# A change to a kernel

A Trainium2 kernel in raw Bass. Each change is traced through the code before it is run; then its result is given, and at the end why.

## The inputs

From the reference program:

~~~python
D_MODEL = 1024
BATCH = 1
SEQ = 1024
DEPTH = 1
POOL_WINDOWS = (2, 4, 8, 16)
POOL_GROUPS = len(POOL_WINDOWS)
POOL_WIDTH = D_MODEL
POOL_GROUP_DIM = POOL_WIDTH // POOL_GROUPS
SSM_EXPAND = 2
SSM_INNER = SSM_EXPAND * D_MODEL
SSM_HEAD_DIM = 64
SSM_HEADS = SSM_INNER // SSM_HEAD_DIM
SSM_GROUPS = 8
SSM_HEADS_PER_GROUP = SSM_HEADS // SSM_GROUPS
SSM_STATE = 128
SSM_CONV = 4
SSM_CHUNK = 128
SSM_CONV_DIM = SSM_INNER + 2 * SSM_GROUPS * SSM_STATE
SSM_NORM_GROUP = SSM_INNER // SSM_GROUPS
N_BRANCHES = 2
SPLITS = (
    POOL_WIDTH,
    POOL_WIDTH + SSM_INNER,
    POOL_WIDTH + SSM_INNER + SSM_CONV_DIM,
    POOL_WIDTH + SSM_INNER + SSM_CONV_DIM + SSM_HEADS,
    POOL_WIDTH + SSM_INNER + SSM_CONV_DIM + SSM_HEADS + D_MODEL,
)
IN_COLS = POOL_WIDTH + SSM_INNER + SSM_CONV_DIM + SSM_HEADS + N_BRANCHES * D_MODEL
PEER_HEADS = 8
PEER_KEYS = 128
PEER_EXPERTS = PEER_KEYS * PEER_KEYS
PEER_QUERY = 256
PEER_HALF = PEER_QUERY // 2
PEER_TOPK = 16
def setup_inputs(seed: int = 0) -> dict:
    key = jax.random.key(seed)
    ks = jax.random.split(key, 20)
    f32 = jnp.float32
    nrm = lambda k, shape, scale: jax.random.normal(k, shape, f32) * scale
    dt0 = jnp.exp(jax.random.uniform(ks[6], (DEPTH, SSM_HEADS), f32)
                  * (math.log(0.1) - math.log(0.001)) + math.log(0.001))
    return {
        "x": nrm(ks[0], (BATCH, SEQ, D_MODEL), 1.0),
        "w_in": nrm(ks[1], (DEPTH, D_MODEL, IN_COLS), D_MODEL ** -0.5),
        "pool_w": nrm(ks[2], (DEPTH, POOL_GROUPS, POOL_GROUP_DIM, POOL_GROUP_DIM), POOL_GROUP_DIM ** -0.5),
        "pool_scale": 1.0 + nrm(ks[3], (DEPTH, POOL_WIDTH), 0.02),
        "conv_w": nrm(ks[4], (DEPTH, SSM_CONV, SSM_CONV_DIM), SSM_CONV ** -0.5),
        "conv_b": nrm(ks[5], (DEPTH, SSM_CONV_DIM), 0.02),
        "dt_bias": dt0 + jnp.log(-jnp.expm1(-dt0)),
        "a_log": jnp.log(jax.random.uniform(ks[7], (DEPTH, SSM_HEADS), f32, 1.0, 16.0)),
        "d_skip": 1.0 + nrm(ks[8], (DEPTH, SSM_HEADS), 0.02),
        "ssm_norm_w": 1.0 + nrm(ks[9], (DEPTH, SSM_INNER), 0.02),
        "ssm_out": nrm(ks[10], (DEPTH, SSM_INNER, D_MODEL), SSM_INNER ** -0.5),
        "w_out": nrm(ks[11], (DEPTH, D_MODEL, D_MODEL), D_MODEL ** -0.5 * DN_BETA),
        "ln1_g": 1.0 + nrm(ks[12], (DEPTH, D_MODEL), 0.02),
        "ln1_b": nrm(ks[13], (DEPTH, D_MODEL), 0.02),
        "w_q": nrm(ks[14], (DEPTH, D_MODEL, PEER_HEADS * PEER_QUERY), D_MODEL ** -0.5),
        "sub_keys": nrm(ks[15], (DEPTH, 2, PEER_KEYS, PEER_HALF), PEER_HALF ** -0.5),
        "expert_u": nrm(ks[16], (DEPTH, PEER_EXPERTS, D_MODEL), D_MODEL ** -0.5),
        "expert_v": nrm(ks[17], (DEPTH, PEER_EXPERTS, D_MODEL), DN_BETA),
        "ln2_g": 1.0 + nrm(ks[18], (DEPTH, D_MODEL), 0.02),
        "ln2_b": nrm(ks[19], (DEPTH, D_MODEL), 0.02),
    }
def setup_inputs(seed=0):
    import zlib
    import numpy as np
    out = dict(_drawn_inputs(seed))
    spreads = {}
    factors = {'pool_scale': 3.237, 'd_skip': 3.517, 'ssm_norm_w': 2.791, 'ln2_g': 2.907, 'ln2_b': 2.842}
    for name, (base, spread) in spreads.items():
        noise = np.random.default_rng([zlib.crc32(name.encode()), seed]).standard_normal(out[name].shape)
        drawn = base * np.exp(spread * noise) if base else spread * noise
        out[name] = __import__('jax').numpy.asarray(drawn.astype(out[name].dtype))
    for name, factor in factors.items():
        out[name] = (out[name] * factor).astype(out[name].dtype)
    return out
~~~

## The kernel

This version passes the check below. Parts that the changes do not touch are left out, as marked.

~~~python
from contextlib import ExitStack
import concourse.bass as bass
from concourse import mybir
ALU = mybir.AluOpType
ACT = mybir.ActivationFunctionType
AX = mybir.AxisListType
F32 = mybir.dt.float32
U32 = mybir.dt.uint32
BF16 = mybir.dt.bfloat16
ds = bass.ds
P = 128
SEQ = 1024
D = 1024
KD = D // P
T = 256
NT = T // P
CHUNK = (1, 1, 2, 2, 2)
NC = len(CHUNK)
TILES = SEQ // P
FIRST = [sum(CHUNK[:c]) for c in range(NC + 1)]
WINDOWS = (2, 4, 8, 16)
HALO = 16
INNER = 2 * D
HEADS = 32
HD = 64
GROUPS = 8
HG = HEADS // GROUPS
GW = HG * HD
TAPS = 4
PH = 8
KEYS = 128
TOPK = 16
UNITS = NT * PH
CANDIDATES = ((1, 0, 0, 8), (1, 1, 0, 4), (0, 0, 2, 6), (0, 1, 2, 2),
              (1, 0, 8, 8), (1, 1, 4, 4), (0, 0, 8, 8), (0, 1, 4, 4), (1, 2, 2, 3), (0, 2, 3, 2), (1, 3, 3, 1))
FIRST_CAND = sum(n for _, _, _, n in CANDIDATES[:4])
NCAND = sum(n for _, _, _, n in CANDIDATES)
ALPHA = 2.0 ** 0.25
EPS = 1e-5
NEG = -1e30
LOWEST = -3.4028234663852886e38
RING = 4
AJ = 4
BA, BC, BW, BD = 8 * AJ, 12, 4, 8
BLOCKS = BA + BC + BW + BD
MA, MC, MW, MD = 12, 8, 4, 8
TA, TW, TD = 12, 4, 8
ROWS = 12
DIAGS = 8
LEAD = 28
PAIRED = 800
GROUP = 4
LEAD2 = 7
WIDE = 10
AHEAD = 5
TILE = PH * TOPK
PAIRS = TILES * TILE
WIDTHS = ((128, 28, 16, 42, 24), (40, 6, 6, 12, 12), (88, 16, 10, 34, 32), (124, 26, 16, 40, 38), (128, 28, 16, 42, 42))
EARLY = 24
BEGIN = [EARLY + sum(map(sum, WIDTHS[1:c])) - (0 if c else sum(WIDTHS[0])) for c in range(NC)]
END = EARLY + sum(map(sum, WIDTHS[1:]))
PA, PC, PW, PD = 32, 7, 16, 42
ATC = AJ * PA
ATW = ATC + 4 * PC
ATD = ATW + PW
EDGES = (0, ATC, ATW, ATD, ATD + PD, ATD + 2 * PD)
def step(c, off):
    stage = max(n for n in range(5) if EDGES[n] <= max(off, 0))
    length = EDGES[stage + 1] - EDGES[stage]
    return BEGIN[c] + sum(WIDTHS[c][:stage]) + (off - EDGES[stage]) * WIDTHS[c][stage] // length
def position(p):
    c = max(c for c in range(NC) if BEGIN[c] <= p)
    at = p - BEGIN[c]
    for stage, width in enumerate(WIDTHS[c]):
        if at < width:
            return c, EDGES[stage] + at * (EDGES[stage + 1] - EDGES[stage]) // width
        at -= width
def step_of_v(q):
    if q >= PAIRED:
        return q + LEAD2
    return min(q + LEAD, PAIRED)
DECAYS = (7, 8, 10, 11)
CONV = (0, 1, 3, 4)
FILL = 3
def made_main(c, m):
    if CHUNK[c] == NT:
        return True
    if m < AJ * MA:
        return m % MA not in DECAYS[2:]
    return not AJ * MA + MC + 2 <= m < AJ * MA + MC + 4
def made_turn(c, m):
    if m < AJ * TA:
        return not (c < FILL and m % TA in CONV or CHUNK[c] < NT and m % TA in (6, 9))
    return CHUNK[c] == NT or not AJ * TA + 2 <= m < AJ * TA + 4
def ordinals(made, n):
    table, total = [], 0
    for c in range(NC):
        table.append([])
        for m in range(n):
            table[c].append(total)
            total += made(c, m)
    return table + [[total]]
MAIN_AT = ordinals(made_main, AJ * MA + MC + MW + MD)
TURN_AT = ordinals(made_turn, AJ * TA + TW + TD)
def where(q):
    tile = q // TILE
    c = max(c for c in range(NC) if FIRST[c] <= tile)
    return c, tile - FIRST[c], q // TOPK - FIRST[c] * PH
def share_of_pe(p):
    if p >= END:
        return 0.6
    c, off = position(p)
    if off < ATC:
        return SHARES[c][0] if off % PA >= 19 else 0.0
    if off < ATW:
        return 0.0
    if off < ATD:
        return SHARES[c][1]
    return SHARES[c][2] if off < ATD + 30 else SHARES[c][3]
SHARES = ((0.0, 0.0, 0.0, 0.0), (0.0, 0.4, 0.75, 1.0), (0.0, 0.4, 0.75, 1.0), (0.4, 0.4, 0.75, 1.0), (0.4, 0.4, 0.75, 1.0))
def assign_rows():
    on_pe, due = [], 0.0
    for q in range(PAIRS):
# ... lines 124 to 128 left out
        elif edge:
            due = min(due, 1.0)
    order, count = [], {True: 0, False: 0}
    at = 0
# ... lines 133 to 146 left out
SETTLE = 6
def spans_of_bank():
    found = []
    for c in range(NC):
# ... lines 151 to 153 left out
        while p < end:
            stop = min(end, (p // TILE + 1) * TILE)
            if stop - p > SETTLE:
                found.append((c, first, p, stop))
# ... lines 158 to 160 left out
BANKED = spans_of_bank()
ON_PE, ORDER, BOTH = assign_rows()
PLACE = {(table, q): n for n, (table, q, _, _) in enumerate(ORDER)}
SCAN_ROWS, ZY_ROWS = 3, 2
GUESTS = SCAN_ROWS + ZY_ROWS
ENTER, LEAVE = 8, 4
def step_of(n):
    table, q, _, _ = ORDER[n]
    return step_of_v(q) if table else q
def guest_span(c, g):
    begin = step(c, ATW if g < SCAN_ROWS else ATD) + ENTER
    return max(begin, 0), BEGIN[c + 1] - LEAVE if c + 1 < NC else PAIRED + 1
def assign_buffers():
    used, place_of, before, entry = {}, [], [], {}
    for n in range(len(ORDER)):
        p = step_of(n)
        free = list(range(ROWS))
        for g in range(GUESTS):
            for c in range(NC):
                begin, end = guest_span(c, g)
                if begin <= p < end:
                    free.append(ROWS + g)
                    front = c
        b = min(free, key=lambda b: used[b][-1] if b in used else b - 1000)
        before.append(used[b][-1] if b in used else None)
        place_of.append((b, len(used.setdefault(b, []))))
        used[b].append(n)
# ... lines 188 to 190 left out
BUFFER_OF, BEFORE, ENTRY, USED = assign_buffers()
def guests_done(c, by_pe, first, last):
    spans = [range(*guest_span(c, g)) for g in range(GUESTS)]
    return max([ORDER[n][3] for g in range(first, last) for n in USED[ROWS + g]
                if step_of(n) in spans[g] and ORDER[n][2] == by_pe], default=0)
PE_ORDER = [q for q in range(PAIRS) if ON_PE[q]]
PE_NUMBER = {q: n for n, q in enumerate(PE_ORDER)}
def build(nc, x, xt, wblocks, wdt, poolw, pscale, convw, convb, dtb, alog, dskip, normw,
          ln1g, ln1b, ln2g, ln2b, subkt, eu, ev, euv, out):
    with ExitStack() as ctx:
        def sb(name, shape, dt=F32):
            return ctx.enter_context(nc.sbuf_tensor(name, shape, dt))
        def pb(name):
            return ctx.enter_context(nc.psum_tensor(name, [P, 512], F32))
        def sem(name):
            return ctx.enter_context(nc.semaphore(name))
        main = pb("main0"), pb("main1")
        turn = pb("turn0"), pb("turn1")
        hbank = ctx.enter_context(nc.psum_tensor("hbank", [P, D], F32))
# ... lines 210 to 214 left out
        wdt_s = sb("wdt_s", [P, KD, HEADS])
        subk = sb("subk", [P, 2, KEYS])
        lng2, lnb2 = sb("lng2", [P, D]), sb("lnb2", [P, D])
        cw = sb("cw", [P, AJ * 4 * 2, TAPS])
# ... lines 219 to 227 left out
        ident_short, mask_short = sb("ident_short", [P, P], BF16), sb("mask_short", [P, P], BF16)
        mask4 = mask_short[:, :].unsqueeze(1).to_broadcast([P, HG, P])
        iota = sb("iota", [P, NCAND])
        pfix = sb("pfix", [P, 4, 16])
# ... lines 232 to 242 left out
        BT, CT = sb("BT", [P, 2, T]), sb("CT", [P, 2, T])
# ... lines 244 to 260 left out
        NTH = NT * HEADS
# ... lines 262 to 268 left out
        late = sb("late", [P, INNER // P * T])
        yT = late[:, :].rearrange("p (k t) -> p k t", k=INNER // P)
        qT = late[:, 0:1024].rearrange("p (b s t) -> p b s t", b=2, s=2)
        ssb = late[:, 1024:2048].rearrange("p (b r n) -> p b r n", b=2, r=4)
        picked = late[:, 2048:2048 + TOPK * NCAND]
        snext = late[:, 3608:3608 + 2 * KEYS].rearrange("p (s n) -> p s n", s=2)
        bm = late[:, 2976:2976 + 128].rearrange("p (u k) -> p u k", u=8)
        posf = late[:, 3104:3104 + 128].rearrange("p (u k) -> p u k", u=8)
        self_ = late[:, 3232:3232 + 128].rearrange("p (u k) -> p u k", u=8)
        bex = late[:, 3360:3360 + 128].rearrange("p (u k) -> p u k", u=8)
        bsum = late[:, 3488:3488 + 8]
        cnext = late[:, 3496:3496 + 2 * NCAND].rearrange("p (s n) -> p s n", s=2)
        mflat = merged[:, :, :].rearrange("p k t -> p (k t)")
        tm = mflat[:, 0:256].rearrange("p (u s k) -> p u s k", u=8, s=2)
        tf = mflat[:, 256:512].rearrange("p (u s k) -> p u s k", u=8, s=2)
        chosen = mflat[:, 0:512].rearrange("p (x u s k) -> p x u s k", x=2, u=8, s=2)
        pairs = mflat[:, 512:512 + 16 * NCAND].rearrange("p (x u n) -> p x u n", x=2, u=8)
        cand, candi = pairs[:, 0, :, :], pairs[:, 1, :, :]
        tmi = sb("tmi", [P, 8, 2, TOPK], U32)
        pos = sb("pos", [P, 8, TOPK], U32)
        hb = [sb(f"hb{b}", [P, NT, D]) for b in range(2)]
        stats, mv = sb("stats", [P, NT, 2, 6]), sb("mv", [P, NT, 2])
        lstd = sb("lstd", [P, NT])
        lrst = sb("lrst", [P, NT])
        idx = [sb(f"idx{b}", [P, UNITS, TOPK], U32) for b in range(2)]
        gate = [sb(f"gate{b}", [P, UNITS, TOPK]) for b in range(2)]
        hdot, hgel, hact = (sb(n, [P, 2, TOPK]) for n in ("hdot", "hgel", "hact"))
# ... lines 296 to 303 left out
        BOTHS = len(both)
# ... lines 305 to 346 left out
        BANKS = 2
        TURNED = 10
        STATE = 1
        NCONST = 10
        def spread(ap, n):
            s = list(ap.shape)
            return ap.unsqueeze(len(s)).to_broadcast(s + [n])
        def heads(table, t, j, gg):
            return table[:, ds(t * HEADS + j * 2 * HG + gg * HG, HG)]
        def weave(slots, front, per_slot=1, after=0, rest=True):
            for n, _ in enumerate(slots):
                if n >= after:
                    for _ in range(per_slot):
                        next(front, None)
            if rest:
                for _ in front:
                    pass
        def mains(c, m):
            return MAIN_AT[c + m // len(MAIN_AT[0])][m % len(MAIN_AT[0])]
        def turns(c, m):
            return TURN_AT[c + m // len(TURN_AT[0])][m % len(TURN_AT[0])]
        def scans(c, j, s):
            return 2 * AJ * FIRST[c] + 2 * CHUNK[c] * j + s
        def emptied(eng, c, m):
            eng.wait_ge(main_free, mains(c, m) + BANKS)
        def unturned(eng, c, m):
            eng.wait_ge(turn_free, turns(c, m) + BANKS)
        def conv_tile(n):
            return (xs[:, 0:2, :], xs[:, 2:4, :], BT, CT)[n]
        def place(c, x):
            return lambda off: step(c, x + off)
        def row(table, q):
            if q >= PAIRED:
                n = q - PAIRED
                return both[n % BOTHS][:, table * D:(table + 1) * D], both_ready[n % BOTHS], (n // BOTHS + 1) * 16
            r, turns_ = BUFFER_OF[PLACE[table, q]]
            return rows[r], row_ready[r], (turns_ + 1) * 16
        def number(table, q):
            if q >= PAIRED:
                return BOTH[q - PAIRED][2]
            return ORDER[PLACE[table, q]][3]
        def groups_before(q):
            return q // TOPK if q < PAIRED else PAIRED // TOPK + (q - PAIRED) // GROUP
        def rows_of_pe(q):
            return sum(ON_PE[:q])
        block = ctx.enter_context(nc.Block())
        @block.sync
        def _(sp):
            def load_blocks(c, b):
                for r in range(RING):
                    sp.wait_ge(block_done, c * BLOCKS + b + r + 1)
                    sp.dma_start(ring[r][:, :, :], wblocks[ds(b + r, 1), :, :].rearrange("o p (k n) -> (o p) k n", k=KD)
                                 ).then_inc(w_ready[r], 16)
                    if c == 0 and b == 0 and r == 1:
                        load_constants()
            def load_constants():
                for dst_, src in ((wdt_s[:, :, :], wdt), (dtb_s[:, :], dtb.to_broadcast([P, HEADS])),
                                  (a_s[:, :], alog.to_broadcast([P, HEADS])), (cw[:, :, :], convw),
                                  (cbias[:, :], convb), (psc[:, :], pscale), (nw[:, :], normw),
                                  (dsk[:, :], dskip), (subk[:, :, :], subkt),
                                  (lng2[:, :], ln2g.to_broadcast([P, D]))):
                    sp.dma_start(dst_, src).then_inc(const_dma, 16)
            def load_xt(c):
                sp.dma_start(xT[:, :, 0:CHUNK[c] * P], xt[:, :, ds(FIRST[c] * P, CHUNK[c] * P)]).then_inc(xt_ready, 16)
            def superchunk(c):
                for j in range(AJ):
                    load_blocks(c, j * 8)
                    if j:
                        sp.wait_ge(turn_ready, turns(c, (j - 1) * TA + 3) + TURNED)
                    elif c:
                        sp.wait_ge(turn_ready, turns(c - 1, 3 * TA + 3) + TURNED)
                    sp.dma_start(pw[:, :, :], poolw[ds(j, 1), :, :, :].rearrange("o p k n -> (o p) k n")
                                 ).then_inc(pw_ready, 16)
                    load_blocks(c, j * 8 + 4)
                for m in range(2):
                    load_blocks(c, BA + m * 4)
                sp.wait_ge(turn_ready, turns(c, AJ * TA) + TURNED)
                sp.dma_start(xres[:, 0:CHUNK[c], :], x[ds(FIRST[c] * P, CHUNK[c] * P), :].rearrange("(t p) d -> p t d", p=P)).then_inc(xres_ready, 16)
                sp.dma_start(lng1, ln1g.to_broadcast([P, D])).then_inc(xres_ready, 16)
                sp.dma_start(lnb1, ln1b.to_broadcast([P, D])).then_inc(xres_ready, 16)
                for m in range(2):
                    load_blocks(c, BA + 8 + m * 4)
                sp.wait_ge(block_done, c * BLOCKS + BA + BC + RING)
            def rest(c):
                for m in range(2):
                    load_blocks(c, BA + 16 + m * 4)
            load_xt(0)
            for c in range(NC - 1):
                superchunk(c)
                load_xt(c + 1)
                rest(c)
            superchunk(NC - 1)
            rest(NC - 1)
        @block.gpsimd
        def _(pool):
            pool.memset(ones[:, :], 1.0).then_inc(const_made, 1)
            pool.memset(mask[:, :], 0.0).then_inc(const_made, 1)
            pool.wait_ge(const_dma, 16 * NCONST)
            pool.memset(ident[:, :], 0.0).then_inc(const_made, 1)
            pool.wait_ge(const_made, 3)
            pool.affine_select(out=ident[:, :], in_=ident[:, :], compare_op=ALU.not_equal, fill=1.0, base=0,
                               pattern=[[1, P]], channel_multiplier=-1).then_inc(const_made, 1)
            pool.affine_select(out=upper[:, :], in_=ones[:, :], compare_op=ALU.is_ge, fill=0.0, base=0,
                               pattern=[[1, P]], channel_multiplier=-1).then_inc(const_made, 1)
            pool.affine_select(out=mask[:, :], in_=mask[:, :], compare_op=ALU.is_ge, fill=NEG, base=0,
                               pattern=[[1, P]], channel_multiplier=-1).then_inc(const_made, 1)
            pool.iota(iota[:, :], pattern=[[1, NCAND]], base=0, channel_multiplier=0,
                      allow_small_or_imprecise_dtypes=True).then_inc(const_made, 1)
            for w in range(4):
                pool.iota(pfix[:, w, :], pattern=[[1, 16]], base=1, channel_multiplier=0,
                          allow_small_or_imprecise_dtypes=True).then_inc(const_made, 1)
            for n, (table, q, _, _) in enumerate(ORDER):
                (c, _, u), k = where(q), q % TOPK
                r, _ = BUFFER_OF[n]
                if table == 0 and k == 0 and u in (0, 4):
                    pool.wait_ge(idx_ready, c * 2 + u // 4 + 1)
                for front, guest in [ENTRY[n]] if n in ENTRY else []:
                    if guest < SCAN_ROWS:
                        pool.wait_ge(pair_merged, (front + 1) * 4)
                        pool.wait_ge(st_ready, 2 * AJ * (FIRST[front] + CHUNK[front]))
                    else:
                        pool.wait_ge(h_ready, FIRST[front] + CHUNK[front])
                if BEFORE[n] is not None:
                    _, _, by_pe, number_ = ORDER[BEFORE[n]]
                    pool.wait_ge(row_free_pe if by_pe else row_free, number_)
                pool.indirect_dma_start(rows[r], None, (eu, ev)[table],
                                        bass.IndirectOffsetOnAxis(ap=idx[c % 2][:, u, k:k + 1], axis=0)
                                        ).then_inc(row_ready[r], 16)
            for n, (q, _, _) in enumerate(BOTH):
                (c, _, u), k = where(q), q % TOPK
                r = n % BOTHS
                if n == 0:
                    pool.wait_ge(block_done, NC * BLOCKS + RING)
                    pool.wait_ge(idx_ready, NC * 2)
                if n == RING + 4:
                    pool.wait_ge(row_free, guests_done(NC - 1, False, SCAN_ROWS, GUESTS))
                    pool.wait_ge(row_free_pe, guests_done(NC - 1, True, SCAN_ROWS, GUESTS))
                if n == WIDE:
                    pool.wait_ge(row_free, sum(not by_pe for _, _, by_pe, _ in ORDER))
                    pool.wait_ge(row_free_pe, sum(by_pe for _, _, by_pe, _ in ORDER))
                if n >= BOTHS:
                    _, by_pe, number_ = BOTH[n - BOTHS]
                    pool.wait_ge(row_free_pe if by_pe else row_free, number_)
                pool.indirect_dma_start(both[r], None, euv,
                                        bass.IndirectOffsetOnAxis(ap=idx[c % 2][:, u, k:k + 1], axis=0)
                                        ).then_inc(both_ready[r], 16)
        @block.tensor
        def _(pe):
            def block_in(c, turns, n):
                pe.wait_ge(w_ready[n % RING], (c * (BLOCKS // RING) + turns + n // RING + 1) * 16)
                return ring[n % RING]
            def bank(c, m, n):
                pe.wait_ge(main_free, mains(c, m + n) + 1)
                return main[mains(c, m + n) % BANKS]
            def turn_bank(c, m, n):
                pe.wait_ge(turn_free, turns(c, m + n) + 1)
                return turn[turns(c, m + n) % BANKS]
            def channels(c, dst_, w, src):
                tc = CHUNK[c] * P
                for ct in range(2):
                    for k in range(KD):
                        last = pe.matmul(dst_[:, ct * tc:(ct + 1) * tc], w[:, k, ct * P:(ct + 1) * P], src[:, k, 0:tc],
                                         start=(k == 0), stop=(k == KD - 1))
                return last
            def tokens(c, dst_, w, src):
                for t in range(CHUNK[c]):
                    for k in range(KD):
                        last = pe.matmul(dst_[:, t * 256:(t + 1) * 256], src[:, k, t * P:(t + 1) * P], w[:, k, :],
                                         start=(k == 0), stop=(k == KD - 1))
                return last
            def dt_product(c):
                pe.wait_ge(xt_ready, (c + 1) * 16)
                pe.wait_ge(st_used, scans(c, 0, 0) + STATE)
                for t in range(CHUNK[c]):
                    for k in range(KD):
                        last = pe.matmul(stbank[:, 256 + t * HEADS:256 + (t + 1) * HEADS], xT[:, k, t * P:(t + 1) * P],
                                         wdt_s[:, k, :], start=(k == 0), stop=(k == KD - 1))
                last.then_inc(dt_proj, 1)
            def dt_sums(c):
                pe.wait_ge(adt_ready, c + 1)
                nth = CHUNK[c] * HEADS
                pe.matmul(stbank[:, 320:320 + nth], upper[:, :], adt[:, 0:nth], start=True, stop=True)
                pe.matmul(stbank[:, 384:384 + nth], ones[:, :], adt[:, 0:nth], start=True, stop=True).then_inc(acum_ready, 1)
            def scan_scores(c, j, s):
                t, gg = s // 2, s % 2
                lbank = bank(c, j * MA, DECAYS[s])
                pe.matmul(lbank[:, :], ident_short[:, :], mask4, start=True, stop=False,
                          skip_group_check=True)
                for h in range(HG):
                    last = pe.matmul(lbank[:, h * P:(h + 1) * P],
                                     adtc[:, t, gg * HG + h:gg * HG + h + 1].to_broadcast([P, P]), upper[:, :],
                                     start=False, stop=(h == HG - 1), skip_group_check=True)
                last.then_inc(l_ready, 1)
# ... lines 540 to 561 left out
            def convolve(c, j, n):
                pe.wait_ge(conv_raw, (c - FILL) * 4 * AJ + j * 4 + n + 1)
                dst_ = turn_bank(c, j * TA, CONV[n])
                tc = CHUNK[c] * P
                for ct in range(2):
                    for k in range(TAPS):
                        last = pe.matmul(dst_[:, ct * tc:(ct + 1) * tc], cdiag[:, ct, k, :], craw[:, n % 2, ct, k:k + tc],
                                         start=(k == 0), stop=(k == TAPS - 1))
                last.then_inc(turn_ready, 1)
# ... lines 571 to 584 left out
            def until(p):
                nonlocal at
                while at < PAIRS and step_of_v(at) < p:
                    if ON_PE[at]:
                        sum_row(at)
                    at += 1
# ... lines 591 to 651 left out
            def front_a3(c, j):
                until(step(c, (j + 1) * PA + 3))
                pe.wait_ge(yn_ready, c * AJ + j + 1)
                for gg in range(2):
                    dst_ = turn_bank(c, j * TA, 10 + gg)
                    for ct in range(2):
                        for t in range(CHUNK[c]):
                            last = pe.transpose(dst_[:, (ct * CHUNK[c] + t) * P:(ct * CHUNK[c] + t + 1) * P],
                                                yg[:, t, gg * GW + ct * P:gg * GW + (ct + 1) * P], ident[:, :])
                    last.then_inc(turn_ready, 1)
# ... lines 662 to 709 left out
                def query(i, hh):
                    w = block_in(c, (BA + BC + BW) // RING + i, hh)
                    dst_ = bank(c, AJ * MA + MC + MW + i * 4, hh)
                    channels(c, dst_, w, hT).then_inc(block_done, 1)
                def score(i, hh):
                    emptied(pe, c, AJ * MA + MC + MW + i * 4 + hh + 1)
                    dst_ = turn_bank(c, AJ * TA + TW + i * 4, hh)
                    for t in range(CHUNK[c]):
                        for side in range(2):
                            n = t * 2 + side
                            last = pe.matmul(dst_[:, n * KEYS:(n + 1) * KEYS], qT[:, hh % 2, side, t * P:(t + 1) * P],
                                             subk[:, side, :], start=True, stop=True)
                    last.then_inc(turn_ready, 1)
# ... lines 723 to 787 left out
        def _(act):
            def filled(c, blocks, m):
                act.wait_ge(block_done, c * BLOCKS + blocks + RING)
                return main[mains(c, m) % BANKS]
            def turned(c, m, n):
                act.wait_ge(turn_ready, turns(c, m + n) + 1 + TURNED)
                return turn[turns(c, m + n) % BANKS]
# ... lines 795 to 809 left out
            def conv_weights(c, j, n):
                if c < FILL:
                    return
                for ct in range(2):
                    for k in range(TAPS):
                        last = act.activation(cdiag[:, ct, k, :], ident[:, :], ACT.Copy,
                                              scale=cw[:, ds(j * 8 + n * 2 + ct, 1), k:k + 1].rearrange("p a b -> p (a b)"))
                last.then_inc(conv_raw, 1)
# ... lines 818 to 859 left out
            def gelu(q, n):
                b, k = q // TOPK % 2, q % TOPK
                if q >= PAIRED:
                    act.wait_ge(dot_done, q + n - PAIRED)
                else:
                    act.wait_ge(row_free, number(0, q + n - 1))
                act.activation(hgel[:, b, k:k + n], hdot[:, b, k:k + n], ACT.Gelu).then_inc(gelu_ready, 1)
            def diagonal(q):
                n, g = PE_NUMBER[q], q // TOPK
                act.wait_ge(hact_ready, groups_before(q) + 1)
                if n >= DIAGS:
                    act.wait_ge(row_free_pe, n - DIAGS + 1)
                act.activation(vdiag[:, n % DIAGS, :], ident[:, :], ACT.Copy,
                               scale=hact[:, g % 2, q % TOPK:q % TOPK + 1]).then_inc(vdiag_ready, 1)
            def tile_std(t):
                act.wait_ge(ln2_var, t + 1)
                act.activation(pstd[:, :], pstd[:, :], ACT.Sqrt).then_inc(ln2_std, 1)
            def tile_out(t):
                act.wait_ge(out_ready, t + 1)
                act.dma_start(out[ds(t * P, P), :], acc[t % 2][:, :]).then_inc(out_done, 16)
# ... lines 880 to 939 left out
            def silu_z(c, j, g):
                nt = CHUNK[c]
                src = filled(c, j * 8 + 7 + g, j * MA + 6 + 3 * g)[:, 0:nt * GW].rearrange("p (t n) -> p t n", t=nt)
                act.activation(zs[:, 0:nt, g * GW:(g + 1) * GW], src, ACT.Silu).then_inc(main_free, 1)
# ... lines 944 to 973 left out
            def decays(c, j, s):
                n = scans(c, j, s)
                act.wait_ge(l_ready, n + 1)
                act.wait_ge(m_done, n + 1)
                t, gg = s // 2, s % 2
                lbank = main[mains(c, j * MA + DECAYS[s]) % BANKS]
                for h in range(HG):
                    last = act.activation(lexp[:, s % 2, h, :], lbank[:, h * P:(h + 1) * P], ACT.Exp,
                                          bias=nacum[:, ds(t * HEADS + j * 2 * HG + gg * HG + h, 1)])
                last.then_inc(main_free, 1)
# ... lines 984 to 1004 left out
            def turned_y(c, j):
                tc = CHUNK[c] * P
                for gg in range(2):
                    src = turned(c, j * TA, 10 + gg)
                    for ct in range(2):
                        k = j * 4 + gg * 2 + ct
                        last = act.activation(yT[:, ds(k, 1), 0:tc], src[:, ct * tc:(ct + 1) * tc].unsqueeze(1), ACT.Copy,
                                              scale=nw[:, ds(k, 1)])
                    last.then_inc(turn_free, 1)
# ... lines 1014 to 1044 left out
            def front_d(c):
                def query(i, hh):
                    tc = CHUNK[c] * P
                    src = filled(c, BA + BC + BW + i * 4 + hh + 1, AJ * MA + MC + MW + i * 4 + hh
                                 )[:, 0:2 * tc].rearrange("p (a t) -> p a t", a=2)
                    act.copy(qT[:, hh % 2, :, 0:tc], src).then_inc(main_free, 1)
                def score(i, hh):
                    n = 2 * CHUNK[c]
                    src = turned(c, AJ * TA + TW + i * 4, hh)[:, 0:n * KEYS].rearrange("p (a n) -> p a n", a=n)
                    act.wait_ge(topk_done, c * PH + i * 4 + hh + 1)
                    act.copy(ssb[:, hh % 2, 0:n, :], src).then_inc(turn_free, 1)
                def exps(i):
                    act.wait_ge(sm_in, c * 2 + i + 1)
                    all_ = bex[:, 0:4 * CHUNK[c], :]
                    act.activation(all_, all_, ACT.Exp).then_inc(sm_exp, 1)
# ... lines 1060 to 1103 left out
                exps(1)
            act.dma_start(lnb2[:, :], ln2b.to_broadcast([P, D])).then_inc(out_done, 16)
            act.sem_inc(main_free, BANKS)
            act.sem_inc(turn_free, BANKS)
# ... lines 1108 to 1122 left out
        def _(dve):
            def front_dt(c):
# ... lines 1125 to 1133 left out
                dve.drain()
                dve.tensor_tensor(e, v, u, ALU.min).then_inc(dt_abs, 1)
                yield
                dve.wait_ge(dt_exp, c + 1)
                dve.tensor_scalar(u, e, 1.0, None, ALU.add).then_inc(dt_u, 1)
                dve.drain()
                dve.tensor_scalar(dt, u, -1.0, None, ALU.add)
# ... lines 1141 to 1152 left out
                dve.tensor_tensor(ad.rearrange("p (t h) -> p t h", t=nt), dt.rearrange("p (t h) -> p t h", t=nt),
                                  a_s[:, :].unsqueeze(1).to_broadcast([P, nt, HEADS]), ALU.mult).then_inc(adt_ready, 1)
                yield
                dve.wait_ge(acum_ready, c + 1)
                dve.tensor_scalar(na, stbank[:, 320:320 + nth], -1.0, None, ALU.mult)
                dve.drain()
                dve.tensor_tensor(de, stbank[:, 384:384 + nth], na, ALU.add).then_inc(dec_in, 1)
                yield
                dve.wait_ge(dec_ready, c + 1)
                dve.tensor_tensor(de, de, dt, ALU.mult)
                dve.drain()
            def pooling(c, j, first):
# ... lines 1165 to 1168 left out
                E = HALO + tc
                src, dst_, reach = praw, psa, 1
                for w in range(j + 1):
                    lo = 2 * reach - 1
                    dve.tensor_tensor(dst_[:, :, lo:E], src[:, :, lo:E], src[:, :, lo - reach:E - reach], ALU.add)
                    dve.drain()
                    if w < j:
# ... lines 1176 to 1178 left out
                if first:
                    start = 16
                    fixed = yt1[:, 0:32].rearrange("p (a t) -> p a t", a=2)
                    dve.tensor_tensor(fixed, dst_[:, :, HALO:HALO + 16],
                                      pfix[:, j, :].unsqueeze(1).to_broadcast([P, 2, 16]), ALU.mult)
                    dve.drain()
                    dve.scalar_tensor_tensor(out=pooled[:, :, 0:16], in0=fixed, scalar=1.0 / WINDOWS[j],
                                             in1=praw[:, :, HALO:HALO + 16], op0=ALU.mult, op1=ALU.subtract)
                dve.scalar_tensor_tensor(out=pooled[:, :, start:tc], in0=dst_[:, :, HALO + start:E], scalar=1.0 / WINDOWS[j],
                                         in1=praw[:, :, HALO + start:E], op0=ALU.mult, op1=ALU.subtract
                                         ).then_inc(pool_done, 1)
                dve.drain()
                yield
            def convolution(c, j, n):
# ... lines 1193 to 1195 left out
                for k in range(TAPS - 1):
                    for ct in range(2):
                        w = cw[:, ds(j * 8 + n * 2 + ct, 1), k:k + 1].rearrange("p a b -> p (a b)")
                        last = dve.scalar_tensor_tensor(out=dst_[:, ct, :], in0=craw[:, n % 2, ct, k:k + tc], scalar=w,
                                                        in1=dst_[:, ct, :], op0=ALU.mult, op1=ALU.add)
                    if k < TAPS - 2:
                        dve.drain()
                last.then_inc(conv_sum, 1)
                yield
            def merge_pool(c, j):
                unturned(dve, c, j * TA + 3)
                tc = CHUNK[c] * P
                dve.tensor_tensor(merged[:, ds(j * 2, 2), 0:tc], asb[:, :, 0:tc], gps[:, :, 0:tc], ALU.mult)
                for t in range(CHUNK[c]):
                    last = dve.tensor_copy(adtc[:, t, :], adt[:, ds(t * HEADS + j * 2 * HG, 2 * HG)])
                last.then_inc(adtc_ready, 1)
                yield
            def scan_pre(c, j, s):
# ... lines 1214 to 1222 left out
                dve.tensor_tensor(mm[:, s % 2, :, :], lexp[:, s % 2, :, :],
                                  cbs[:, s, :].unsqueeze(1).to_broadcast([P, HG, P]), ALU.mult).then_inc(m_done, 1)
                yield
            def scan_post(c, j, s):
# ... lines 1227 to 1236 left out
                dve.drain()
                dve.tensor_tensor(yt1[:, :], yt1[:, :], ybank[:, 0:GW], ALU.add).then_inc(y_free, 1)
                dve.wait_ge(st_ready, n + 1)
                dve.tensor_tensor(st, st, stbank[:, 0:GW], ALU.add).then_inc(st_used, 1)
                yield
                dve.drain()
# ... lines 1243 to 1247 left out
            def rms_scale(c, j):
                steps = 2 * CHUNK[c]
                yield
                dve.wait_ge(rms_sqrt, c * AJ + j + 1)
                dve.reciprocal(rmsr[:, 0:steps], rms[:, 0:steps]).then_inc(rms_rstd, 1)
                yield
            def scan(c, j):
                unturned(dve, c, j * TA + 8)
                yield from scan_pre(c, j, 0)
                steps = 2 * CHUNK[c]
                for s in range(steps):
                    if s < steps - 1:
                        yield from scan_pre(c, j, s + 1)
                    yield from scan_post(c, j, s)
                yield from rms_scale(c, j)
            def front_pair(c, q):
                tc = CHUNK[c] * P
                g, m = (a[:, q % 2, :, :].rearrange("p a b -> p (a b)")[:, 0:2 * tc].rearrange("p (a t) -> p a t", a=2)
                        for a in (lexp, mm))
                dst_ = merged[:, 2 * q:2 * q + 2, 0:tc]
                emptied(dve, c, AJ * MA + 2 * q + 2)
                dve.tensor_tensor(m, m, g, ALU.mult)
                dve.drain()
                dve.tensor_tensor(dst_, dst_, m, ALU.add).then_inc(pair_merged, 1)
                yield
            def front_w(c):
                for t in range(CHUNK[c]):
# ... lines 1275 to 1277 left out
                    h = hb[c % 2][:, t, :]
                    dve.scalar_tensor_tensor(out=h, in0=xres[:, t, :], scalar=ALPHA, in1=h, op0=ALU.mult, op1=ALU.add)
                    dve.drain()
                    yield
# ... lines 1282 to 1285 left out
                    dve.drain()
                    dve.tensor_scalar(lstd[:, t:t + 1], mv[:, t, 1:2], EPS, None, ALU.add).then_inc(ln1_var, 1)
                    yield
                    dve.wait_ge(ln1_std, FIRST[c] + t + 1)
                    dve.reciprocal(lrst[:, t:t + 1], lstd[:, t:t + 1])
                    dve.drain()
                    dve.scalar_tensor_tensor(out=h, in0=h, scalar=mv[:, t, 0:1], in1=lng1, op0=ALU.subtract, op1=ALU.mult)
                    dve.drain()
                    yield
                    dve.scalar_tensor_tensor(out=h, in0=h, scalar=lrst[:, t:t + 1], in1=lnb1, op0=ALU.mult, op1=ALU.add
                                             ).then_inc(h_ready, 1)
                    if t == CHUNK[c] - 1:
# ... lines 1298 to 1311 left out
                        dve.match_replace(snext[:, side, :], tm[:, u, side, 0:8], s[side], LOWEST)
                    dve.drain()
                    yield
                    for side in range(2):
                        dve.max(tm[:, u, side, 8:16], snext[:, side, :])
                    dve.drain()
                    for side in range(2):
                        last = dve.max_index(tmi[:, u, side, 8:16], tm[:, u, side, 8:16], snext[:, side, :])
                    yield
                last.then_inc(topk_done, 1)
            def candidates(c):
                n_u = 4 * CHUNK[c]
                dve.drain()
                dve.tensor_copy(tf[:, 0:n_u, :, :], tmi[:, 0:n_u, :, :])
                dve.drain()
                dve.tensor_scalar(tf[:, 0:n_u, 0, :], tf[:, 0:n_u, 0, :], float(KEYS), None, ALU.mult)
                dve.drain()
                src, dst_ = chosen[:, :, 0:n_u, :, :], pairs[:, :, 0:n_u, :]
                at = 0
                for along, fixed, lo, n in CANDIDATES:
                    other = src[:, :, :, 1 - along, fixed:fixed + 1].to_broadcast([P, 2, n_u, n])
                    dve.tensor_tensor(dst_[:, :, :, at:at + n], src[:, :, :, along, lo:lo + n], other, ALU.add)
                    at += n
                    if at == FIRST_CAND:
                        yield
                dve.drain()
                yield
                for u in range(0, n_u, 2):
                    for a in range(2):
                        dve.max(bm[:, u + a, 0:8], cand[:, u + a, :])
                    dve.drain()
                    for a in range(2):
                        dve.max_index(pos[:, u + a, 0:8], bm[:, u + a, 0:8], cand[:, u + a, :])
                        dve.match_replace(cnext[:, a, :], bm[:, u + a, 0:8], cand[:, u + a, :], LOWEST)
                    dve.drain()
                    for a in range(2):
                        dve.max(bm[:, u + a, 8:16], cnext[:, a, :])
                    dve.drain()
                    for a in range(2):
                        dve.max_index(pos[:, u + a, 8:16], bm[:, u + a, 8:16], cnext[:, a, :])
                    yield
                dve.drain()
                dve.tensor_copy(posf[:, 0:n_u, :], pos[:, 0:n_u, :])
                dve.tensor_tensor(bex[:, 0:n_u, :], bm[:, 0:n_u, :], bm[:, 0:n_u, 0:1].to_broadcast([P, n_u, TOPK]),
                                  ALU.subtract).then_inc(sm_in, 1)
                dve.drain()
                yield
            def pick(u, units, k, n):
                shape = [P, units, 8, n]
                wide = picked[:, 0:units * 8 * n].rearrange("p (u k n) -> p u k n", u=units, k=8)
                number_ = iota[:, 0:n].unsqueeze(1).unsqueeze(1).to_broadcast(shape)
                at_ = posf[:, u:u + units, k:k + 8].unsqueeze(3).to_broadcast(shape)
                expert = candi[:, u:u + units, 0:n].unsqueeze(2).to_broadcast(shape)
                dve.tensor_tensor(wide, number_, at_, ALU.is_equal)
                dve.drain()
                dve.tensor_tensor(wide, wide, expert, ALU.mult)
                dve.drain()
                dve.tensor_reduce(self_[:, u:u + units, k:k + 8], wide, AX.X, ALU.add)
                dve.drain()
            def choose(c, i):
                nt = CHUNK[c]
                n_u = 4 * nt
                for u in range(0, n_u, 4):
                    pick(u, 4, 0, FIRST_CAND)
                    yield
                    for a in range(u, u + 4, 2):
                        pick(a, 2, 8, NCAND)
                        yield
                dve.wait_ge(sm_exp, c * 2 + i + 1)
                sums = bsum[:, 0:n_u]
                dve.tensor_reduce(sums, bex[:, 0:n_u, :], AX.X, ALU.add)
                dve.drain()
                dve.reciprocal(sums, sums)
                dve.drain()
                for t in range(nt):
                    to = ds(t * PH + i * 4, 4)
                    last = dve.tensor_copy(idx[c % 2][:, to, :], self_[:, t:n_u:nt, :])
                    dve.tensor_tensor(gate[c % 2][:, to, :], bex[:, t:n_u:nt, :],
                                      spread(sums.rearrange("p (h t) -> p h t", t=nt)[:, :, t], TOPK), ALU.mult)
                last.then_inc(idx_ready, 1)
                dve.drain()
                yield
            def front_d(c, i):
                for hh in range(4):
                    yield from side_topk(c, i, hh)
                yield from candidates(c)
                yield from choose(c, i)
            def dot(p):
                g, k = divmod(p, TOPK)
                c, t, _ = where(p)
                r, ready, landed = row(0, p)
                dve.wait_ge(ready, landed)
                h = hb[c % 2][:, t, :]
                for n, (_, _, first, stop) in enumerate(BANKED):
                    if p == first:
                        dve.wait_ge(h_banked, n + 1)
                    if first <= p < stop:
                        h = hbank[:, :]
                last = dve.tensor_tensor_reduce(r, r, h, 1.0, 0.0, ALU.mult, ALU.add, hdot[:, g % 2, k:k + 1])
                last.then_inc(dot_done if p >= PAIRED else row_free, 1)
            def weights(q, n):
                g, k = divmod(q, TOPK)
                b = g % 2
                c, _, u = where(q)
                dve.wait_ge(gelu_ready, groups_before(q) + 1)
                dve.tensor_tensor(hact[:, b:b + 1, k:k + n], hgel[:, b:b + 1, k:k + n],
                                  gate[c % 2][:, ds(u, 1), k:k + n], ALU.mult).then_inc(hact_ready, 1)
            summed = weighed = 0
            def sum_row(q):
# ... lines 1421 to 1430 left out
                dve.scalar_tensor_tensor(out=a, in0=r, scalar=hact[:, g % 2, k:k + 1],
                                         in1=a, op0=ALU.mult, op1=ALU.add).then_inc(row_free, 1)
                summed = number(1, q)
            def start_tile(t):
                c, at, _ = where(t * TILE)
                h = hb[c % 2][:, at, :]
                dve.wait_ge(out_done, max(t, 1) * 16)
                dve.tensor_scalar(acc[t % 2][:, :], h, ALPHA, None, ALU.mult)
                dve.drain()
            def finish_tile(t):
# ... lines 1441 to 1443 left out
                for half in range(2):
                    o = a[:, half * 512:(half + 1) * 512]
                    last = dve.tensor_tensor(o, o, vbank[half][:, :], ALU.add)
                last.then_inc(vsum_read, 1)
                yield
# ... lines 1449 to 1453 left out
                dve.drain()
                dve.tensor_scalar(pstd[:, :], pmv[:, 1:2], EPS, None, ALU.add).then_inc(ln2_var, 1)
                yield
                yield
# ... lines 1458 to 1460 left out
                dve.drain()
                dve.scalar_tensor_tensor(out=a, in0=a, scalar=pmv[:, 0:1], in1=lng2[:, :], op0=ALU.subtract, op1=ALU.mult)
                yield
                dve.drain()
                dve.scalar_tensor_tensor(out=a, in0=a, scalar=prst[:, :], in1=lnb2[:, :], op0=ALU.mult, op1=ALU.add
                                         ).then_inc(out_ready, 1)
                yield
            finishing = iter(())
            def pair(p):
# ... lines 1470 to 1485 left out
                if p == PAIRED:
                    dot(p)
                next(finishing, None)
                if due and due % TILE == 0 and step_of_v(due - 1) == p:
                    finishing = finish_tile(due // TILE - 1)
            due = 0
            at = step(0, 0)
            def until(p):
                nonlocal at
                for o in range(at, p):
                    pair(o)
                at = max(at, p)
            def weave(p, front, steps):
                nonlocal at
                start, done = at, 0
                for o in range(start, p):
                    pair(o)
                    while done * (p - start) < (o + 1 - start) * steps:
                        next(front, None)
                        done += 1
                at = max(at, p)
                for _ in front:
                    pass
# ... lines 1509 to 1520 left out
            for w in range(4):
                dve.tensor_scalar(pfix[:, w, :], pfix[:, w, :], float(WINDOWS[w]), None, ALU.min)
            dve.drain()
            dve.reciprocal(pfix[:, :, :], pfix[:, :, :])
            dve.drain()
            for w in range(4):
                dve.tensor_scalar(pfix[:, w, :], pfix[:, w, :], float(WINDOWS[w]), None, ALU.mult)
            dve.wait_ge(const_dma, 16 * NCONST)
            dve.wait_ge(a_made, 1)
            dve.tensor_scalar(a_s[:, :], a_s[:, :], -1.0, None, ALU.mult).then_inc(dve_ready, 1)
            dve.drain()
            for c in range(NC):
# ... lines 1533 to 1567 left out
_OUT = (1, SEQ, D)
def kernel(**inputs):
# ... lines 1570 to 1576 left out
    def blk(w, col):
        return w[:, col:col + 256].reshape(KD, P, 256).transpose(1, 0, 2).reshape(P, KD * 256)
# ... lines 1579 to 1588 left out
    def by_block(v):
        v = v.reshape(-1, 4096)
        cols = []
        for j in range(AJ):
            for c0 in (512 * j, 512 * j + 256, INNER + 256 * j, INNER + D + 256 * j):
                cols += [v[:, c0:c0 + P], v[:, c0 + P:c0 + 2 * P]]
        return np.stack(cols, 0).transpose(2, 0, 1)
# ... lines 1596 to 1615 left out
    args = [nc.dram_tensor(k, v.shape, mybir.dt.from_np(v.dtype), kind="ExternalInput").ap() for k, v in arrays.items()]
    args.append(nc.dram_tensor("h_out", (SEQ, D), F32, kind="ExternalOutput").ap())
# ... lines 1618 to 1621 left out
~~~

## The check

Each version is built for the chip and then run in the instruction-level simulator with its race detector on. The run must end, and the outputs must be finite and agree with the reference within bounds. A version can fail by a data race, a semaphore race, a deadlock, NaN or inf, wrong values, a read of memory that it has not written, or a refusal by the build. The simulator fills memory that was never written with NaN and refuses most reads of bytes that still belong to an earlier tile. The race detector takes semaphore waits and drains, with what follows from them, as order. Queue order serves between TensorE's matmuls and transposes, except in the row-tile case below; on another engine it does not order a compute instruction's write after an earlier compute instruction's read, whatever the distance. It also counts as data races, when nothing orders them, two engines on one PSUM bank and 32-partition quadrant, reads included; two matmuls from different row tiles of one tiling mode into one bank and quadrant; and two Pool instructions in which different Q7 cores both read or both write the same 16 partitions, the cores being counted from each operand's start partition. A wait on an engine's compute instruction covers its earlier compute instructions. Most reads of SBUF or PSUM bytes last written under another tensor's name are refused, padding included.

## Change 1, to the kernel above

~~~diff
--- before.py
+++ after.py
@@ -5,6 +5,7 @@
 ACT = mybir.ActivationFunctionType
 AX = mybir.AxisListType
 F32 = mybir.dt.float32
+I32 = mybir.dt.int32
 U32 = mybir.dt.uint32
 BF16 = mybir.dt.bfloat16
 ds = bass.ds
@@ -35,6 +36,7 @@
               (1, 0, 8, 8), (1, 1, 4, 4), (0, 0, 8, 8), (0, 1, 4, 4), (1, 2, 2, 3), (0, 2, 3, 2), (1, 3, 3, 1))
 FIRST_CAND = sum(n for _, _, _, n in CANDIDATES[:4])
 NCAND = sum(n for _, _, _, n in CANDIDATES)
+EXPERTS = KEYS * KEYS
 ALPHA = 2.0 ** 0.25
 EPS = 1e-5
 NEG = -1e30
@@ -450,7 +452,7 @@
                                pattern=[[1, P]], channel_multiplier=-1).then_inc(const_made, 1)
             pool.affine_select(out=mask[:, :], in_=mask[:, :], compare_op=ALU.is_ge, fill=NEG, base=0,
                                pattern=[[1, P]], channel_multiplier=-1).then_inc(const_made, 1)
-            pool.iota(iota[:, :], pattern=[[1, NCAND]], base=0, channel_multiplier=0,
+            pool.iota(iota[:, :], pattern=[[EXPERTS, NCAND]], base=0, channel_multiplier=0,
                       allow_small_or_imprecise_dtypes=True).then_inc(const_made, 1)
             for w in range(4):
                 pool.iota(pfix[:, w, :], pattern=[[1, 16]], base=1, channel_multiplier=0,
@@ -1352,21 +1354,22 @@
                     yield
                 dve.drain()
                 dve.tensor_copy(posf[:, 0:n_u, :], pos[:, 0:n_u, :])
+                dve.tensor_tensor(candi[:, 0:n_u, :], candi[:, 0:n_u, :], iota[:, :].unsqueeze(1).to_broadcast([P, n_u, NCAND]),
+                                  ALU.add)
                 dve.tensor_tensor(bex[:, 0:n_u, :], bm[:, 0:n_u, :], bm[:, 0:n_u, 0:1].to_broadcast([P, n_u, TOPK]),
                                   ALU.subtract).then_inc(sm_in, 1)
+                dve.tensor_scalar(posf[:, 0:n_u, :], posf[:, 0:n_u, :], float(EXPERTS), None, ALU.mult)
                 dve.drain()
                 yield
             def pick(u, units, k, n):
                 shape = [P, units, 8, n]
-                wide = picked[:, 0:units * 8 * n].rearrange("p (u k n) -> p u k n", u=units, k=8)
-                number_ = iota[:, 0:n].unsqueeze(1).unsqueeze(1).to_broadcast(shape)
+                apart = picked[:, 0:units * 8 * n]
                 at_ = posf[:, u:u + units, k:k + 8].unsqueeze(3).to_broadcast(shape)
                 expert = candi[:, u:u + units, 0:n].unsqueeze(2).to_broadcast(shape)
-                dve.tensor_tensor(wide, number_, at_, ALU.is_equal)
-                dve.drain()
-                dve.tensor_tensor(wide, wide, expert, ALU.mult)
-                dve.drain()
-                dve.tensor_reduce(self_[:, u:u + units, k:k + 8], wide, AX.X, ALU.add)
+                dve.tensor_tensor(apart.bitcast(I32).rearrange("p (u k n) -> p u k n", u=units, k=8), expert, at_, ALU.subtract)
+                dve.drain()
+                dve.tensor_reduce(self_[:, u:u + units, k:k + 8],
+                                  apart.bitcast(U32).rearrange("p (u k n) -> p u k n", u=units, k=8), AX.X, ALU.min)
                 dve.drain()
             def choose(c, i):
                 nt = CHUNK[c]
~~~

### Trace

1. The hunks in order:
   - `I32` is a new dtype name. `EXPERTS = KEYS * KEYS` = 16384.
   - Pool's `iota(iota[:, :])` gets step 16384 in place of 1. It has the same tile [P, NCAND] and the same `const_made` increment.
   - `candidates`: a new `tensor_tensor` adds `iota` into `candi` (in `merged`), and a new `tensor_scalar` multiplies `posf` (in `late`) by 16384 after the `sm_in` increment.
   - `pick`: is_equal, mult and reduce-add become subtract into an I32 view of `picked` (in `late`) and reduce-min over a U32 view. One drain goes with the removed instruction.

2. Sizes. NCAND = 8+4+6+2+8+4+8+4+3+2+1 = 50 and FIRST_CAND = 20. The largest iota value is 49·16384 = 802816. `candi` holds key0·128 + key1, from 0 to 16383, so the sum is at most 819199. Every value is below 2^24, where the Trainium skill (VectorE) says integers stay exact in the fp32 ALU. All additions and products are exact.

3. Does the subtraction select the right expert? The element for candidate n and position p is e + (n−p)·16384.
   - With n = p it is e, in 0..16383.
   - With n = p+1 it is at least 16384.
   - With n = p−1 it is at most 16383−16384 = −1. Stored as I32 and read as U32, that is about 4.29e9.
   - The smallest negative, 0−49·16384, reads as about 4.294e9. Rounding these large values to fp32 leaves them far above 16383.

   The minimum is exactly e, and `self_` is F32, which holds it. This closes on the arithmetic.

4. Can p lie outside the narrow window of `pick(u, 4, 0, FIRST_CAND)`? Then no element with n = p would exist and the min would be wrong. The first four CANDIDATES give i=0, j 0..7; i=1, j 0..3; j=0, i 2..7; and j=1, i 2..3. Those 20 pairs are exactly those with (i+1)(j+1) ≤ 8, so a top-8 sum lies among them. The same bound served the old mask. Closed.

5. Shapes and views in `pick`. The first form uses 4·8·20 = 640 words, the second 2·8·50 = 800. `picked` is `late[:, 2048:2848]`, and `bm` starts at 2976. Both bitcasts keep 4-byte elements at word addresses and stay in `late`, so the reader sees bytes written by the preceding instruction under that name. The operands are SBUF operands of VectorE, the reduce is along the free axis, and its output is F32, so no low-precision accumulation arises.

6. Ordering inside `pick`. The subtract reads `candi` and `posf` and writes `apart`. Then comes `dve.drain()`, the reduce reads `apart`, and another `dve.drain()` stands before the next pick overwrites it. The removed drain stood between two instructions that are now one. Closed for both directions.

7. Who makes `iota` before the new read in `candidates`? Pool writes it before the four `pfix` iotas, all counted on `const_made`. DVE consumes `pfix` at its start, and the old `pick` on the same engine already needed `iota`. The wait itself is in left-out lines (1509 to 1520). The new reader comes long after that start, so nothing printed moves the read ahead of it. The other reader, `number_`, is removed, so no place expects 0, 1, 2 any more.

8. Does `candi` meet a hazard? It is written by the CANDIDATES loop, followed by `dve.drain()`, more drains in the u loop, and the drain ahead of `tensor_copy(posf...)`. Of the two halves of `pairs`, the max and max_index instructions read only `cand`. After the add comes `dve.drain()` before `choose`. The next `candidates` rewrites `pairs` from fresh sums, so the offset is not added twice. Closed.

9. The `posf` pair. The instructions run in this order:
   - `dve.tensor_copy(posf[:, 0:n_u, :], pos[:, 0:n_u, :])` writes posf.
   - `dve.tensor_tensor(candi..., ALU.add)` touches `merged` and `iota`.
   - `dve.tensor_tensor(bex..., ALU.subtract).then_inc(sm_in, 1)` touches `bm` and `bex`.
   - `dve.tensor_scalar(posf..., float(EXPERTS), None, ALU.mult)` reads and rewrites posf.
   - `dve.drain()`.

   Is the read ordered after the copy's write? There is no `yield` in the stretch, so `weave` cannot insert a `pair` with its waits. There is no drain and no DVE wait on `sm_in`; that semaphore is waited on by ScalarE in `exps`. For c=0 (n_u = 4) both instructions cover 64 words per partition, and for c=2 (n_u = 8) 128 words. They are the same bytes both times.

10. Do the two intervening instructions count as order? The Trainium skill (VectorE) warns that the per-instruction DRAIN does not make a same-engine read-after-write safe, though it measured that one intervening DVE op removed the stale read on silicon. The detector's order is semaphore waits and drains, with queue order serving between TensorE instructions. Distance on the chip is therefore not an edge it is stated to accept.

    The surrounding code agrees. In the u loop, `dve.max` for a=0 and a=1 is followed by a drain before `max_index`, although a=1's reader would have had two instructions in between. The last normalization in `finish_tile` drains after a `yield`, with other DVE work possible in between. The write-after-write on the same words lacks an edge too.

11. Values along this path, if execution is in order, are right by step 3, so the fault is one of ordering. The `sm_in` increment on `bex` covers the copy for others, but nothing makes DVE itself wait. ScalarE touches `bex` only, and the added multiply touches `posf` only, so there is no cross-engine clash.

12. Weighing. Arithmetic, window, views, `iota` and `candi` all close. What remains is `posf`, copied and then scaled in place with neither drain nor wait between, met in the first `candidates(0)` and on every schedule. The doubt is whether the detector lets a read-after-write pass at distance two. The forecast is a data race on `posf`, with a pass as the alternative.

Verdict before the run: it fails with a data race (chance of passing: 30 in 100).

### Result

The version failed with a data race.

~~~text
RaceCondition: Single-core race (core 0)
READ(late) without proper synchronization with prior op WRITE(late) which is DVE instruction #332, but this READ is only synchronized with DVE instructions through #331.
Prior Instruction I-22131 : DVE TensorCopy out=[dt.float32@late_set+3104:[[4096, 128], [1, 64]]] in=[dt.uint32@pos_set:[[128, 128], [1, 64]]] 
Current Instruction I-22134 : DVE TensorScalarPtr out=[dt.float32@late_set+3104:[[4096, 128], [1, 64]]] in=[dt.float32@late_set+3104:[[4096, 128], [1, 64]], 16384] op0=AluOpType.mult reverse0=False op1=AluOpType.bypass reverse1=False apply_transpose=False is_tensor_scalar_addr=False is_scalar_tensor_tensor=False is_tensor_tensor_scan=False negate_second_output=False 
~~~

## Trying a fix

Step 9 found this fault: I-22131 is the copy from `pos` into `posf` (`late_set+3104`, 64 words), DVE #332; I-22134 is the scale by 16384, synchronized only through #331. A drain directly before the scale orders both its read and its overwrite.

~~~diff
--- before.py
+++ after.py
@@ -1359,4 +1359,5 @@
                 dve.tensor_tensor(bex[:, 0:n_u, :], bm[:, 0:n_u, :], bm[:, 0:n_u, 0:1].to_broadcast([P, n_u, TOPK]),
                                   ALU.subtract).then_inc(sm_in, 1)
+                dve.drain()
                 dve.tensor_scalar(posf[:, 0:n_u, :], posf[:, 0:n_u, :], float(EXPERTS), None, ALU.mult)
                 dve.drain()
~~~

The new drain puts the copy's write before the scale, and the existing drain puts the scale before `pick`. No semaphore count or tensor size changes. A second fault could still hide in the integer views of `picked`, in the min over U32, or in the left-out wait for `iota`; the printed arithmetic, drains and `late` layout speak against the first two, so a pass is likely. Chance of passing: 88 in 100.

The patched version passed the check.

The run confirms the cause and, in the simulator, the arithmetic of the change; the patched version was not run on a chip. It cures the fault: the copy ends before the scale reads or overwrites `posf`. The drain also holds the scale behind the `candi` add and the `bex` subtract. Directly after `dve.tensor_copy(posf...)` it would order the copy as well and leave those two unordered with the scale, but hold them behind the copy.

## Why change 1 failed

The rule comes from the check: waits and drains make order on DVE, and instruction distance does not. Before the change the copy was the last write to `posf` in `candidates`, and its next reader, in `pick`, came after `dve.drain()`.

On the chip, the Trainium skill (VectorE) says the per-instruction flush does not make a read-after-write safe, yet it measured that one intervening DVE op removed the stale read. Two intervene here, so that measurement points away from stale data, but it covers other instruction pairs and is no guarantee. Chip outcome: unclear, not run.

The trace in hindsight. The forecast was right. Step 9 decided it by listing the four instructions with no drain or wait, and step 10 supplied the rule. The result settles the doubt in step 12: a read-after-write with two instructions between is refused. The patched version keeps the same `pick`, `iota` step and `candi` add and passes, so steps 3 to 6 and 8 held in the simulator. Step 7 rested partly on left-out lines for the `const_made` wait.

To carry over. When an added VectorE instruction reads or overwrites a buffer that the same engine wrote earlier, or overwrites one that it read earlier, look for a drain or wait that orders the two; unrelated instructions in between, or an increment that leads to no wait on that engine, directly or through another engine, give the checker no order.
